# A change to a kernel

A Trainium2 kernel in Tile. Each change is traced through the code before it is run; then its result is given, and at the end why.

## The inputs

From the reference program:

~~~python
D_MODEL = 1024
BATCH = 1
SEQ = 512
DEPTH = 2
N_MIXERS = 2
N_LAYERS_A = (DEPTH + 1) // 2
N_LAYERS_B = DEPTH // 2
A_HEADS = 4
A_QK_DIM = D_MODEL // (2 * A_HEADS)
A_V_DIM = D_MODEL // A_HEADS
A_CHUNK = 128
A_HQ = A_HEADS * A_QK_DIM
A_HV = A_HEADS * A_V_DIM
A_IN_COLS = 2 * A_HQ + 2 * A_HV + 2 * A_HEADS
B_HEADS = 8
B_HEAD_DIM = D_MODEL // (2 * B_HEADS)
B_V_DIM = 2 * B_HEAD_DIM
B_ROT_DIM = B_HEAD_DIM // 4
ROPE_THETA = 500000.0
Q_BLOCK = 128
B_IN_COLS = 3 * D_MODEL
N_EXPERTS = 16
N_GROUPS = 4
EXPERTS_PER_GROUP = N_EXPERTS // N_GROUPS
TOP_K = 2
D_EXPERT = 512
MOE_BLOCK = 128
EPS = 1e-6
kernel_name = "hybrid_mlstm_diffattn_grouped_moe"
_drawn_inputs = setup_inputs
def setup_inputs(seed: int = 0) -> dict:
    key = jax.random.key(seed)
    ks = jax.random.split(key, 24)
    f32 = jnp.float32
    nrm = lambda k, shape, s: jax.random.normal(k, shape, f32) * s
    offs = jax.random.randint(ks[2], (BATCH, 1), 0, 4096, dtype=jnp.int32)
    positions = offs + jnp.arange(SEQ, dtype=jnp.int32)[None, :]
    f_bias = jnp.linspace(3.0, 6.0, A_HEADS, dtype=f32)[None, :] + nrm(ks[8], (N_LAYERS_A, A_HEADS), 0.1)
    i_bias = nrm(ks[9], (N_LAYERS_A, A_HEADS), 0.1)
    return {
        "x": nrm(ks[0], (BATCH, SEQ, D_MODEL), 1.0),
        "c": nrm(ks[1], (BATCH, D_MODEL), 1.0),
        "positions": positions,
        "norm1": 1.0 + nrm(ks[3], (DEPTH, D_MODEL), 0.02),
        "norm2": 1.0 + nrm(ks[4], (DEPTH, D_MODEL), 0.02),
        "w_ada": nrm(ks[5], (DEPTH, D_MODEL, 6 * D_MODEL), 0.5 * D_MODEL ** -0.5),
        "b_ada": nrm(ks[6], (DEPTH, 6 * D_MODEL), 0.02),
        "a_w_in": nrm(ks[7], (N_LAYERS_A, D_MODEL, A_IN_COLS), D_MODEL ** -0.5),
        "a_b_if": jnp.concatenate([i_bias, f_bias], axis=-1),
        "a_h_norm": 1.0 + nrm(ks[10], (N_LAYERS_A, A_HV), 0.02),
        "a_w_out": nrm(ks[11], (N_LAYERS_A, A_HV, D_MODEL), A_HV ** -0.5),
        "b_w_in": nrm(ks[12], (N_LAYERS_B, D_MODEL, B_IN_COLS), D_MODEL ** -0.5),
        "b_q_norm": 1.0 + nrm(ks[13], (N_LAYERS_B, B_HEAD_DIM), 0.02),
        "b_k_norm": 1.0 + nrm(ks[14], (N_LAYERS_B, B_HEAD_DIM), 0.02),
        "b_lam_q1": nrm(ks[15], (N_LAYERS_B, B_HEAD_DIM), 0.1),
        "b_lam_k1": nrm(ks[16], (N_LAYERS_B, B_HEAD_DIM), 0.1),
        "b_lam_q2": nrm(ks[17], (N_LAYERS_B, B_HEAD_DIM), 0.1),
        "b_lam_k2": nrm(ks[18], (N_LAYERS_B, B_HEAD_DIM), 0.1),
        "b_o_norm": 1.0 + nrm(ks[19], (N_LAYERS_B, B_V_DIM), 0.02),
        "b_w_out": nrm(ks[20], (N_LAYERS_B, D_MODEL, D_MODEL), D_MODEL ** -0.5),
        "w_router": nrm(ks[21], (D_MODEL, N_EXPERTS), D_MODEL ** -0.5),
        "router_bias": nrm(ks[22], (N_EXPERTS,), 0.01),
        "moe_w_gu": nrm(ks[23], (DEPTH, N_EXPERTS, D_MODEL, 2 * D_EXPERT), D_MODEL ** -0.5),
        "moe_w_down": nrm(jax.random.fold_in(key, 99), (DEPTH, N_EXPERTS, D_EXPERT, D_MODEL), D_EXPERT ** -0.5),
    }
def setup_inputs(seed=0):
    import zlib
    import numpy as np
    out = dict(_drawn_inputs(seed))
    spreads = {}
    factors = {'norm1': 2.78,
     'a_h_norm': 3.254,
     'b_q_norm': 8.0,
     'b_k_norm': 8.0,
     'b_lam_q1': 2.977,
     'b_lam_k1': 3.399,
     'b_lam_q2': 3.238,
     'b_lam_k2': 4.015,
     'b_o_norm': 5.079}
    for name, (base, spread) in spreads.items():
        noise = np.random.default_rng([zlib.crc32(name.encode()), seed]).standard_normal(out[name].shape)
        drawn = base * np.exp(spread * noise) if base else spread * noise
        out[name] = __import__('jax').numpy.asarray(drawn.astype(out[name].dtype))
    for name, factor in factors.items():
        out[name] = (out[name] * factor).astype(out[name].dtype)
    return out
~~~

## The kernel

This version passes the check below. Parts that the changes do not touch are left out, as marked.

~~~python
import math
from contextlib import ExitStack
from itertools import chain
import numpy as np
import concourse.bass as bass
import concourse.tile as tile
from concourse import mybir
from concourse.bass import ds
from concourse._compat import with_exitstack
F32 = mybir.dt.float32
F32R = mybir.dt.float32r
BF16 = mybir.dt.bfloat16
I32 = mybir.dt.int32
AF = mybir.ActivationFunctionType
ALU = mybir.AluOpType
AX = mybir.AxisListType
PSUM = bass.MemoryType.PSUM
DRAM = bass.MemoryType.DRAM
P = 128
S = 512
D = 1024
NT = S // P
NK = D // P
EPS = 1e-6
NEG = -1e30
AH = 4
ADV = 256
AQK = 512
BH = 8
BHD = 64
ROPE_HALF = 8
ROPE_THETA = 500000.0
NE = 16
EPG = 4
DE = 512
OOB = 1 << 20
N_RAW = 3
N_RAW2 = 7
N_RAW3 = 3
MAGIC = 12582912.0
# ... lines 41 to 44 left out
def trunk(ctx, tc, x, c, positions, norm1, norm2, w_ada, b_ada, a_w_in, a_b_if, a_h_norm, a_w_out,
# ... lines 46 to 48 left out
    V, A, T, G, SP = nc.vector, nc.scalar, nc.tensor, nc.gpsimd, nc.sync
    const = ctx.enter_context(tc.tile_pool(name="const", bufs=1))
    raws = ctx.enter_context(tc.tile_pool(name="raws", bufs=N_RAW))
    wsp = ctx.enter_context(tc.tile_pool(name="wsp", bufs=3))
    small = ctx.enter_context(tc.tile_pool(name="small", bufs=2))
    dram = ctx.enter_context(tc.tile_pool(name="dram", bufs=1, space=DRAM))
    ps_mm = ctx.enter_context(tc.tile_pool(name="ps_mm", bufs=4, space=PSUM))
    ps_y = ctx.enter_context(tc.tile_pool(name="ps_y", bufs=2, space=PSUM))
    ps_t = ctx.enter_context(tc.tile_pool(name="ps_t", bufs=2, space=PSUM))
    def mm_tile(name):
        return ps_mm.tile([P, 512], F32, tag="mm", name=name)
    def y_tile(name):
        return ps_y.tile([P, 512], F32, tag="y", name=name)
    def t_tile(name):
        return ps_t.tile([P, 512], F32, tag="t", name=name)
    queue = []
    clock = [0, 0]
    def later(delay, fn):
        clock[1] += 1
        queue.append((clock[0] + delay * 1.5, clock[1], fn))
    def run_first():
        first = min(queue, key=lambda q: q[:2])
        queue.remove(first)
        first[2]()
    def step(most=2):
        clock[0] += 1
        for _ in range(most):
            if queue and min(q[0] for q in queue) <= clock[0]:
                run_first()
    def drain():
        while queue:
            clock[0] = max(clock[0], min(q[0] for q in queue))
            run_first()
    live = {}
    def take(what, most):
        while live.get(what, 0) >= most:
            run_first()
        live[what] = live.get(what, 0) + 1
    def give(what):
        live[what] -= 1
    xt = []
    for t in range(NT):
        x_t = const.tile([P, D], F32, name=f"x{t}")
        SP.dma_start(x_t, x[0, t * P:(t + 1) * P, :])
        xt.append(x_t)
    jp = const.tile([P, P], F32, name="jp")
    G.iota(jp, pattern=[[1, P]], base=0, channel_multiplier=-1, allow_small_or_imprecise_dtypes=True)
    ident = const.tile([P, P], F32, name="ident")
    V.tensor_scalar(ident, jp, 0.0, None, op0=ALU.is_equal)
    before = const.tile([P, P], BF16, name="before")
    V.tensor_scalar(before, jp, 0.0, None, op0=ALU.is_gt)
    maskT = const.tile([P, P], F32, name="maskT")
    V.tensor_scalar(maskT, jp, 0.0, NEG, op0=ALU.is_lt, op1=ALU.mult)
    maskW = const.tile([P, S], F32, name="maskW")
    V.memset(maskW[:, 0:S - P], 0.0)
    V.tensor_scalar(maskW[:, S - P:], jp, 0.0, NEG, op0=ALU.is_gt, op1=ALU.mult)
    ones_b = const.tile([P, P], BF16, name="ones_b")
    V.memset(ones_b, 1.0)
    ones_f = const.tile([P, P], F32, name="ones_f")
    V.memset(ones_f, 1.0)
    nhalf = const.tile([P, 16], F32, name="nhalf")
    V.memset(nhalf, -0.5)
    upto_f = const.tile([P, P], F32, name="upto_f")
    V.tensor_scalar(upto_f, jp, 0.0, None, op0=ALU.is_ge)
    with tc.tile_pool(name="start", bufs=1) as start:
        vrow = start.tile([P, P], F32, name="vrow")
# ... lines 115 to 117 left out
        vrow2 = start.tile([16, P], F32, name="vrow2")
        A.dma_start(vrow2, norm2.rearrange("l (r p) -> (l r) p", p=P))
        pv = t_tile("pv")
        T.transpose(pv[:, 0:120], vrow[0:120, :], ident[0:120, 0:120])
        T.transpose(pv[:, 128:144], vrow2, ident[0:16, 0:16])
    vcol = const.tile([P, 144], F32, name="vcol")
# ... lines 124 to 128 left out
    cact = const.tile([P, NK], F32, name="cact")
    A.activation(cact, vcol[:, 96:104], AF.Silu)
    wrt = const.tile([P, NK, NE], F32, name="wrt")
    rbias = const.tile([P, NE], F32, name="rbias")
    eidx = const.tile([P, 2, NE], F32, name="eidx")
    left = const.tile([P, EPG, EPG], F32, name="left")
    jidx = const.tile([1, 8, NE], F32, name="jidx")
    val = const.tile([P, NT, 2, 2], I32, name="val")
    marks = const.tile([P, NT, 2, 3], F32, name="marks")
    slot = const.tile([P, P], F32, name="slot")
    lists, h2ds, yds = [], [], []
    for l in range(2):
        lists.append(dram.tile([S * NE, 2], I32, name=f"list{l}"))
        h2ds.append(dram.tile([S, D], F32, name=f"h2d{l}"))
        yds.append(dram.tile([2 * S, D], F32, name=f"yd{l}"))
    def moe_constants():
        fill = room[0].tile([P, P], I32, name="fill")
        G.memset(fill, OOB)
        G.dma_start(wrt, w_router.rearrange("(k p) e -> p k e", p=P))
        G.dma_start(rbias, router_bias.rearrange("(o e) -> o e", o=1).to_broadcast([P, NE]))
        G.iota(eidx, pattern=[[0, 2], [1, NE]], base=0, channel_multiplier=0, allow_small_or_imprecise_dtypes=True)
        G.iota(left, pattern=[[1, EPG], [-1, EPG]], base=0, channel_multiplier=0, allow_small_or_imprecise_dtypes=True)
        V.tensor_scalar(left, left, 0.0, None, op0=ALU.is_gt)
        G.iota(jidx, pattern=[[1, 8], [0, NE]], base=0, channel_multiplier=0, allow_small_or_imprecise_dtypes=True)
        G.iota(val[:, :, :, 0], pattern=[[2 * P, NT], [1, 2]], base=0, channel_multiplier=2)
        G.iota(val[:, :, :, 1], pattern=[[P, NT], [0, 2]], base=0, channel_multiplier=1)
        small_ints = dict(allow_small_or_imprecise_dtypes=True)
        G.iota(marks[:, :, :, 0], pattern=[[1, NT], [0, 2]], base=1, channel_multiplier=0, **small_ints)
        G.iota(marks[:, :, :, 1], pattern=[[0, NT], [1, 2]], base=0, channel_multiplier=2, **small_ints)
        G.iota(marks[:, :, :, 2], pattern=[[0, NT], [0, 2]], base=0, channel_multiplier=1, **small_ints)
        G.iota(slot, pattern=[[1, P]], base=0, channel_multiplier=0, **small_ints)
        for l in range(2):
            G.dma_start(lists[l].rearrange("(p f) two -> p (f two)", p=P), fill)
    def load(src, a, n, name, where=None):
        pool, tag, bufs = where or (raws, "raw", N_RAW)
        raw = pool.tile([P, a, n], F32, tag=tag, name=name, bufs=bufs)
        SP.dma_start(raw, src)
        return raw
    def split(raw, a, n, name):
        hi = wsp.tile([P, a, n], F32R, tag="whi", name=name + "h")
        lo = wsp.tile([P, a, n], F32R, tag="wlo", name=name + "l")
        A.activation(hi, raw, AF.Copy)
        V.tensor_tensor(lo, raw, hi.bitcast(F32), op=ALU.subtract)
        return hi, lo
    def triple(p0, p1, xh, xl, hi, lo, first, last):
        hi, lo = hi.rearrange("p o n -> p (o n)"), lo.rearrange("p o n -> p (o n)")
        T.matmul(p0, xh, hi[:, 0:512], start=first, stop=False)
        T.matmul(p1, xh, hi[:, 512:], start=first, stop=False)
        T.matmul(p0, xh, lo[:, 0:512], start=False, stop=False)
        T.matmul(p1, xh, lo[:, 512:], start=False, stop=False)
        T.matmul(p0, xl, hi[:, 0:512], start=False, stop=last)
        T.matmul(p1, xl, hi[:, 512:], start=False, stop=last)
    wk = lambda w: w.rearrange("(k p) n -> p k n", p=P)
    room = [None, 2, []]
    mod = const.tile([P, 2, 6, NK], F32, name="mod")
    def ada(l, j):
        if room[2]:
            room[2].pop()()
        acc = room[0].tile([P, D], F32, tag="acc", name=f"acc{l}{j}", bufs=room[1])
        for ch in range(4):
# ... lines 189 to 200 left out
    def ada_sums(l, j, acc):
        ps = t_tile(f"psada{l}{j}")
        for k in range(NK):
            T.matmul(ps[:, k:k + 1], acc[:, k * P:(k + 1) * P], ones_f[:, 0:1], start=True, stop=True)
        V.tensor_tensor(mod[:, l, j], ps[:, 0:NK], badc[:, l, j], op=ALU.add)
    def ada_half(l, hf, where):
        accs = []
        for i, j in enumerate((1, 0)):
            acc = room[0].tile([P, D], F32, tag="acc", name=f"acc{l}{j}{hf}", bufs=2)
# ... lines 210 to 221 left out
        def sums():
            ps = t_tile(f"psada{l}{hf}")
            for i in range(2):
                for k in range(4):
                    T.matmul(ps[:, (1 - i) * 4 + k:(1 - i) * 4 + k + 1], accs[i][:, k * P:(k + 1) * P],
                             ones_f[:, 0:1], start=True, stop=True)
            c4 = slice(hf * 4, hf * 4 + 4)
            V.tensor_tensor(mod[:, l, 0:2, c4], ps[:, 0:8].rearrange("p (j k) -> p j k", j=2), badc[:, l, 0:2, c4],
                            op=ALU.add)
        return sums
    def modulation_parts(l):
        for i, j in (((0, 2), (0, 3), (0, 4), (0, 5), (1, 0), (1, 1)), ((1, 2), (1, 3), (1, 4), (1, 5)))[l]:
            yield from ada(i, j)
    def modscale(l, j, nrm, name):
        a = small.tile([P, NK], F32, tag="modscale", name=name, bufs=4)
        V.tensor_scalar(a, mod[:, l, j], 1.0, None, op0=ALU.add)
        V.tensor_tensor(a, a, nrm, op=ALU.mult)
        return a
    def rowbcast(dst, col):
        for hf in range(2):
            ps = t_tile("psrow")
            for k in range(4):
                T.transpose(ps[:, k * P:(k + 1) * P], col[:, hf * 4 + k:hf * 4 + k + 1].to_broadcast([P, P]), ident)
            A.activation(dst[:, hf * 512:(hf + 1) * 512], ps, AF.Copy)
    def rstd_of(src, ncol, count, name):
        r = small.tile([P, ncol], F32, tag=f"rstd{ncol}", name=name, bufs=4)
        V.tensor_scalar(r, src, 1.0 / count, EPS, op0=ALU.mult, op1=ALU.add)
        G.tensor_tensor(r, r, nhalf[:, 0:ncol], op=ALU.pow)
        return r
    def normed(t, xn, name, on=V):
        ss = small.tile([P, 1], F32, tag="ss", name="ss" + name, bufs=4)
        A.activation(xn, xt[t], AF.Square, accum_out=ss)
        r = rstd_of(ss, 1, D, "r" + name)
        if on is A:
            A.activation(xn, xt[t], AF.Copy, scale=r)
        else:
            on.tensor_scalar(xn, xt[t], r, None, op0=ALU.mult)
        return xn
    def normed_T(l, pool):
        xn4 = pool.tile([P, NT, D + 4], F32, tag="xn", name=f"xn4{l}")
        xT = pool.tile([P, NK, S], F32, tag="xnT", name=f"xnT{l}")
# ... lines 263 to 275 left out
    def modulated(l, xT, hhi, hlo, kts=range(NK)):
        k0, k1 = kts[0], kts[-1] + 1
        a1 = small.tile([P, NK], F32, tag="modscale", name=f"a1_{l}{k0}", bufs=4)
        V.tensor_scalar(a1[:, k0:k1], mod[:, l, 1, k0:k1], 1.0, None, op0=ALU.add)
        V.tensor_tensor(a1[:, k0:k1], a1[:, k0:k1], n1c[:, l, k0:k1], op=ALU.mult)
        sh = mod[:, l, 0]
        for kt in kts:
            V.tensor_scalar(xT[:, kt], xT[:, kt], a1[:, kt:kt + 1], sh[:, kt:kt + 1], op0=ALU.mult, op1=ALU.add)
            A.activation(hhi[:, kt], xT[:, kt], AF.Copy)
            V.tensor_tensor(hlo[:, kt], xT[:, kt], hhi[:, kt].bitcast(F32), op=ALU.subtract)
    def rows_to_T(row, t, dhi, dlo, name):
        for hf in range(2):
            ps = t_tile(f"{name}{hf}")
            for k in range(4):
                kt = hf * 4 + k
                T.transpose(ps[:, k * P:(k + 1) * P], row[:, kt * P:(kt + 1) * P], ident)
            pv3 = ps.rearrange("p (k t) -> p k t", k=4)
            dh = dhi[:, hf * 4:hf * 4 + 4, t * P:(t + 1) * P]
            A.activation(dh, pv3, AF.Copy)
            V.tensor_tensor(dlo[:, hf * 4:hf * 4 + 4, t * P:(t + 1) * P], pv3, dh.bitcast(F32), op=ALU.subtract)
    def strip(w, col0, name, mix, n=512):
        a = 1024 // n
        for k0 in range(0, NK, 2 * a):
            raw = load(wk(w[k0 * P:(k0 + 2 * a) * P, col0:col0 + n]), 2 * a, n, f"{name}w{k0}")
            for k in (0, a):
                yield k0 + k, split(raw[:, k:k + a], a, n, f"{name}s{k0 + k}")
                next(mix, None)
    def proj_rows(hhi, hlo, w, col0, evac, name, mix, n=512):
        ps = [mm_tile(f"{name}p{t}")[:, 0:n] for t in range(NT)]
        for kt0, (hi, lo) in strip(w, col0, name, mix, n):
# ... lines 306 to 317 left out
        ps = [mm_tile(f"{name}p{h}") for h in range(4)]
        for kt0, (hi, lo) in strip(w, col0, name, mix):
# ... lines 320 to 329 left out
    def residual(t, n0, ps, grow):
        tmp = small.tile([P, 512], F32, tag="restmp", name="restmp", bufs=1)
        V.tensor_tensor(tmp, ps, grow[:, n0:n0 + 512], op=ALU.mult)
        V.tensor_tensor(xt[t][:, n0:n0 + 512], xt[t][:, n0:n0 + 512], tmp, op=ALU.add)
    def out_proj(l, half, grow, hi, lo, w_out, mods, done):
        ts = (2 * half, 2 * half + 1)
        ps = {(t, n): mm_tile(f"po{l}{t}{n}") for t in ts for n in range(2)}
        parts = {}
        def products(t, kt):
            triple(ps[t, 0], ps[t, 1], hi[:, kt, t * P:(t + 1) * P], lo[:, kt, t * P:(t + 1) * P],
                   *parts[kt], kt == 0, kt == NK - 1)
            if kt == NK - 1:
                for n in range(2):
                    residual(t, n * 512, ps[t, n], grow)
                done(t)
            step()
        for ch in range(4):
# ... lines 347 to 358 left out
    def mlstm(outer, mods):
        w_in = a_w_in[0]
        hhi = outer.tile([P, NK, S], F32R, tag="hhi", name="hhi")
        hlo = outer.tile([P, NK, S], F32R, tag="hlo", name="hlo")
        with ExitStack() as st:
            pool = st.enter_context(tc.tile_pool(name="mls", bufs=1))
# ... lines 365 to 368 left out
            def second_half():
                sums = ada_half(0, 1, ((pool, "h8", 2), (pool, "h8", 2), None, None))
                yield
                sums()
                modulated(0, xT, hhi, hlo, range(4, 8))
                yield
            wg_raw = pool.tile([P, NK, 2 * AH], F32, name="wg_raw")
            G.dma_start(wg_raw, wk(w_in[:, 3072:3080]))
            bif = pool.tile([P, 2 * AH], F32, name="bif")
            G.dma_start(bif, a_b_if[0:1, :].to_broadcast([P, 2 * AH]))
            hn = pool.tile([P, D], F32, name="hn")
            G.dma_start(hn, a_h_norm[0:1, :].to_broadcast([P, D]))
            later(12, moe_constants)
            gt = lambda name: pool.tile([P, NT, AH], F32, name=name)
            NCH = NT * AH
            av, wv, ie, dec, enm, nm, b, bl = (gt(n) for n in ("av", "wv", "ie", "dec", "enm", "nm", "b", "bl"))
            as4 = lambda ps, o: ps[:, o:o + NCH].rearrange("p (t h) -> p t h", t=NT)
            def gates_split():
                wg = pool.tile([P, NK, 4 * AH], F32R, name="wg")
                G.tensor_copy(wg[:, :, 0:8], wg_raw)
                G.tensor_tensor(wg[:, :, 8:16], wg_raw, wg[:, :, 0:8].bitcast(F32), op=ALU.subtract)
                later(8, lambda: gates_logits(wg))
            def gates_logits(wg):
                psg = t_tile("psg")
                for kt in range(NK):
                    T.matmul(psg[0:16], wg[:, kt], hhi[:, kt], start=kt == 0, stop=False)
                    T.matmul(psg[0:16], wg[:, kt], hlo[:, kt], start=False, stop=kt == NK - 1)
                gT = pool.tile([16, S], F32, name="gT")
                A.activation(gT, psg[0:16], AF.Copy)
                later(2, lambda: gates_turn(gT))
            def gates_turn(gT):
# ... lines 400 to 403 left out
                ga = pool.tile([P, NT, 2 * AH], F32, name="ga")
# ... lines 405 to 418 left out
            def gates_sums(ig, lf):
                psb = t_tile("psb")
                lf2 = lf.rearrange("p t h -> p (t h)")
                T.matmul(psb[:, 0:NCH], upto_f, lf2, start=True, stop=True)
                T.matmul(psb[:, NCH:2 * NCH], ones_f, lf2, start=True, stop=True)
                V.tensor_copy(b, as4(psb, 0))
                V.tensor_copy(bl, as4(psb, NCH))
                V.tensor_tensor(av, ig, b, op=ALU.subtract)
                later(3, gates_rows)
            def gates_rows():
                psa = t_tile("psa")
                T.transpose(psa[0:NCH, 0:P], av.rearrange("p t h -> p (t h)"), ident)
                ar = pool.tile([NCH, P], F32, name="ar")
                cm = pool.tile([NCH, P], F32, name="cm")
                V.tensor_copy(ar, psa[0:NCH, 0:P])
                V.tensor_tensor_scan(cm, ar, ar, NEG, op0=ALU.max, op1=ALU.max)
                later(3, lambda: gates_cols(cm))
            def gates_cols(cm):
# ... lines 437 to 440 left out
                mp = pool.tile([P, NT + 1, AH], F32, name="mp")
# ... lines 442 to 457 left out
            qT = pool.tile([P, AH, S], F32, tag="qT", name="qT")
            kT = pool.tile([P, AH, S], F32, tag="kT", name="kT")
# ... lines 460 to 465 left out
            va = pool.tile([P, NT, AH, ADV + 1], F32, tag="xn", name="va")
            V.memset(va[:, :, :, ADV:ADV + 1], 1.0)
            hrows = [pool.tile([P, 2, D], F32, tag="h8", name=f"hrow{q}", bufs=2) for q in range(2)]
            hrow = lambda t: hrows[t // 2][:, t % 2]
            core = pool.tile([P, NK, S], F32, tag="xnT", name="core").rearrange("p k s -> p (k s)")
            W = 2 * (ADV + 1)
# ... lines 472 to 476 left out
            def prep(g, i):
# ... lines 478 to 483 left out
                dT = pool.tile([P, 2, P], F32, tag="dT", name=f"dT{g}{i}", bufs=2)
                V.tensor_tensor(dT, ps[:, 0:2 * P].rearrange("p (h t) -> p h t", h=2),
                                maskT[:, None, :].to_broadcast([P, 2, P]), op=ALU.add)
                if i:
                    qis[g, i] = pool.tile([P, 2, P], F32, tag="qi", name=f"qi{g}{i}", bufs=2)
# ... lines 489 to 495 left out
                sTs[g, i] = pool.tile([P, 2, P], F32, tag="sT", name=f"sT{g}{i}", bufs=3)
                V.tensor_tensor(sTs[g, i], py[:, 0:2 * P].rearrange("p (h t) -> p h t", h=2), dT, op=ALU.mult)
            def kprep(g, i):
                take("kws", 2)
                kw[g, i] = kws[len(kw) % 2]
                ps = t_tile(f"k{g}{i}")
                for n in range(2):
                    T.transpose(ps[:, n * P:(n + 1) * P], kT[:, 2 * g + n, cs[i]], ident)
                for n in range(2):
                    V.tensor_scalar(kw[g, i][:, n], ps[:, n * P:(n + 1) * P], wv[:, i, 2 * g + n:2 * g + n + 1], None,
                                    op0=ALU.mult)
            def numer(g, i):
# ... lines 508 to 515 left out
                r = pool.tile([P, 2], F32, tag="r2", name=f"r2{g}{i}", bufs=2)
# ... lines 517 to 520 left out
                ss = pool.tile([P, 2], F32, tag="ss2", name=f"ss2{g}{i}", bufs=2)
                for n in range(2):
                    junk = pool.tile([P, ADV], BF16, tag="jk", name=f"jk{i}{n}", bufs=1)
# ... lines 524 to 528 left out
                gate(g, i)
            def gate(g, i):
                ready[g, i] = ready.get((g, i), 0) + 1
                if ready[g, i] == 2:
                    hr = hrow(i)[:, g * 512:(g + 1) * 512].rearrange("p (h d) -> p h d", h=2)
                    V.tensor_tensor(hr, hr, nums[i][:, :, 0:ADV], op=ALU.mult)
            def update(g, i):
                give("kws")
                for n in range(2):
                    h = 2 * g + n
                    pn = y_tile(f"c{i}{h}")
                    T.matmul(pn[:, 0:ADV + 1], kw[g, i][:, n], va[:, i, h], start=True, stop=True)
                    if i == 0:
                        V.tensor_copy(cst[:, h], pn[:, 0:ADV + 1])
                    else:
                        V.scalar_tensor_tensor(cst[:, h], cst[:, h], dec[:, i, h:h + 1], pn[:, 0:ADV + 1],
                                               op0=ALU.mult, op1=ALU.add)
            def pair(g):
                for i in range(NT):
                    later(1 + 4 * i, lambda i=i: prep(g, i))
                    later(5 + 4 * i, lambda i=i: numer(g, i))
                    if i < NT - 1:
                        later(2 + 4 * i, lambda i=i: kprep(g, i))
                        later(6 + 4 * i, lambda i=i: update(g, i))
            def evac_v(t, ps, s):
                A.activation(va[:, t, 2 * s:2 * s + 2, 0:ADV], ps.rearrange("p (h d) -> p h d", h=2), AF.Copy)
            def evac_o(t, ps, s):
                hr = hrow(t)[:, s * 512:(s + 1) * 512]
                A.activation(hr, ps, AF.Sigmoid)
                V.tensor_tensor(hr, hr, hn[:, s * 512:(s + 1) * 512], op=ALU.mult)
                gate(s, t)
# ... lines 560 to 569 left out
            h2hi = outer.tile([P, NK, S], F32R, tag="hhi", name="h2hi")
            h2lo = outer.tile([P, NK, S], F32R, tag="hlo", name="h2lo")
# ... lines 572 to 578 left out
    def rope_tables(pool):
        pos_i = pool.tile([P, NT], I32, name="pos_i")
        G.dma_start(pos_i, positions[0, :].rearrange("(t p) -> p t", p=P))
        pos = pool.tile([P, NT], F32, name="pos")
        V.tensor_copy(pos, pos_i)
        freq = pool.tile([P, ROPE_HALF], F32, name="freq")
# ... lines 585 to 587 left out
        ang, n, r, q = (pool.tile(shape, F32, name=nm) for nm in ("ang", "nturn", "rem", "quad"))
# ... lines 589 to 601 left out
    def attention(outer, mods):
# ... lines 603 to 605 left out
        hhi = outer.tile([P, NK, S], F32R, tag="hhi", name="hhi1")
        hlo = outer.tile([P, NK, S], F32R, tag="hlo", name="hlo1")
        with ExitStack() as st:
            pool = st.enter_context(tc.tile_pool(name="att", bufs=1))
# ... lines 610 to 612 left out
            lamv = pool.tile([P, 4, BHD], F32, name="lamv")
            for i, v in enumerate((b_lam_q1, b_lam_k1, b_lam_q2, b_lam_k2)):
                G.dma_start(lamv[:, i], v[0:1, :].to_broadcast([P, BHD]))
            lam2 = pool.tile([P, 2], F32, name="lam2")
            nlam = pool.tile([P, 1], F32, name="nlam")
# ... lines 618 to 623 left out
            onr = pool.tile([P, 1], F32, name="onr")
# ... lines 625 to 627 left out
            for nm, w in (("q", b_q_norm), ("k", b_k_norm)):
                wr = pool.tile([P, R2], F32, name=f"wr{nm}")
                G.dma_start(wr, w[0:1, 0:R2].to_broadcast([P, R2]))
                wc = pool.tile([P, 1], F32, name=f"wc{nm}")
# ... lines 632 to 634 left out
                tab = pool.tile([P, NT, 2 * R2], F32, name=f"tab{nm}")
# ... lines 636 to 643 left out
            qT = pool.tile([P, BH, S], F32, tag="xnT", name="qTb")
            kT = pool.tile([P, BH, S], F32, name="kTb")
            v = pool.tile([P, NT, D + 4], F32, tag="xn", name="vb")
            orow = [pool.tile([P, BH, P], F32, name=f"orow{j}") for j in range(NT)]
            oss = pool.tile([P, NT, BH], F32, name="oss")
            pending = [BH] * NT
            def evac_qk(t, ps, dst, tab, wc, h0, nh):
                ng, n = 2 * nh, nh * P
                take("qrow", 4)
                row = pool.tile([P, 512], F32, tag="qrow", name="qrow", bufs=4)[:, 0:n]
                sq = pool.tile([P, 512], F32, tag="p1", name="qsq", bufs=3)[:, 0:n]
                ss = pool.tile([P, 8], F32, tag="qss", name="qss", bufs=3)[:, 0:ng]
# ... lines 656 to 661 left out
                rot = pool.tile([P, 8, R2], F32, tag="rot", name="rot", bufs=2)[:, 0:ng]
# ... lines 663 to 667 left out
                def turn():
                    give("qrow")
                    pt = t_tile("qkT")[:, 0:n]
                    for h in range(nh):
                        T.transpose(pt[:, h * P:(h + 1) * P], row[:, h * P:(h + 1) * P], ident)
                    A.activation(dst[:, h0:h0 + nh, t * P:(t + 1) * P], pt.rearrange("p (h t) -> p h t", h=nh),
                                 AF.Copy, scale=wc)
                later(6, turn)
            def scores(j, h):
# ... lines 677 to 680 left out
                mx = pool.tile([P, 6], F32, tag="mx", name=f"mx{j}{h}", bufs=4)
                for cc in range(2):
# ... lines 683 to 686 left out
                    p = pool.tile([P, S], F32, tag=f"p{cc}", name=f"p{j}{h}{cc}", bufs=3)
# ... lines 688 to 699 left out
            def probs_T(j, h, p0, mx):
                take("aT", 2)
                give("p0")
                n = (j + 1) * P
                pt = t_tile(f"aT{j}{h}")
                for kb in range(j + 1):
                    T.transpose(pt[:, kb * P:(kb + 1) * P], p0[:, kb * P:(kb + 1) * P], ident)
                aT = pool.tile([P, S], F32, tag="aT", name=f"aTs{j}{h}", bufs=2)
                A.activation(aT[:, 0:n], pt[:, 0:n], AF.Copy)
                later(2, lambda: values(j, h, aT, mx))
            def values(j, h, aT, mx):
# ... lines 711 to 717 left out
                junk = pool.tile([P, P], BF16, tag="ojk", name="ojk")
# ... lines 719 to 722 left out
            def heads(js, hs, gap):
                for n, (j, h) in enumerate((j, h) for j in js for h in hs):
                    later(1 + gap * n, lambda j=j, h=h: scores(j, h))
# ... lines 726 to 734 left out
            ohi = outer.tile([P, NK, S], F32R, tag="hhi", name="ohi")
            olo = outer.tile([P, NK, S], F32R, tag="hlo", name="olo")
            def heads_to_T(j):
                r = rstd_of(oss[:, j], BH, P, f"ors{j}")
                V.tensor_tensor(orow[j], orow[j], r[:, :, None].to_broadcast([P, BH, P]), op=ALU.mult)
                later(3, lambda: heads_turn(j))
            def heads_turn(j):
                for hf in range(2):
# ... lines 743 to 747 left out
                    o32 = pool.tile([P, S], F32, tag="aT", name="o32", bufs=2)
# ... lines 749 to 759 left out
    def ranks(pool, dst, v, n):
        shape = [P, n, EPG, EPG]
        other, own = v[:, :, None, :].to_broadcast(shape), v[:, :, :, None].to_broadcast(shape)
        gt, eq = (pool.tile(shape, F32, tag=f"{nm}{n}", name=nm, bufs=1) for nm in ("gt", "eq"))
        V.tensor_tensor(eq, other, own, op=ALU.is_equal)
        V.tensor_tensor(gt, other, own, op=ALU.is_gt)
        V.tensor_tensor(eq, eq, left[:, None].to_broadcast(shape), op=ALU.mult)
        V.tensor_tensor(gt, gt, eq, op=ALU.add)
        V.tensor_reduce(dst, gt, axis=AX.X, op=ALU.add)
    def route(l, ahead, pool, h2d, lst_d):
        arow, srow = (pool.tile([P, D], F32, name=n) for n in ("arow", "srow"))
        rowbcast(arow, modscale(l, 4, n2c[:, l], f"a2_{l}"))
        rowbcast(srow, mod[:, l, 3])
        gw = ahead.tile([P, 2, NT], F32, name="gw")
        lst = ahead.tile([P, NE, 2], I32, name="lst")
        count = ahead.tile([1, NE], F32, name="count")
        eid = ahead.tile([P, 2, NT], F32, name="eid")
        pk = ahead.tile([P, 2, NT], F32, name="pk")
        ohb = pool.tile([P, NT, NE], BF16, name="ohb")
        xgs = [ahead.tile([P, D], F32, name=f"xg{i}") for i in range(2)]
        psr, psl = {}, []
        g4 = lambda v: v.rearrange("p t (g e) -> p (t g) e", e=EPG)
        def tile_done(t):
            h2 = pool.tile([P, D], F32, name=f"h2{t}") if t < 2 else xgs[t - 2]
            normed(t, h2, f"e{l}{t}", A)
            on = G if t < 2 else V
            on.tensor_tensor(h2, h2, arow, op=ALU.mult)
            on.tensor_tensor(h2, h2, srow, op=ALU.add)
            later(2, lambda: turn(t, h2))
        def turn(t, h2):
            h2T = pool.tile([P, NK, P], F32, tag="h2T", name=f"h2T{t}", bufs=2)
# ... lines 791 to 801 left out
        def logits(t, h2T):
            if t % 2 == 0:
                psr[t // 2] = y_tile(f"psr{t}")
            o = psr[t // 2][:, (t % 2) * NE:(t % 2 + 1) * NE]
            for kt in range(NK):
                T.matmul(o, h2T[:, kt], wrt[:, kt], start=kt == 0, stop=kt == NK - 1)
            if t % 2:
                choose(t // 2)
        def choose(q):
            r3 = lambda n: pool.tile([P, 2, NE], F32, tag=n, name=n, bufs=2)
# ... lines 812 to 816 left out
            gs = pool.tile([P, 2, 4], F32, tag="gs", name="gs", bufs=2)
            grk = pool.tile([P, 2, 4], F32, tag="grk", name="grk", bufs=2)
# ... lines 819 to 826 left out
        def place(q, sc, ohs, tmp):
# ... lines 828 to 840 left out
            for k, oh in enumerate(ohs):
                told = pool.tile([P, 2, 3, NE], BF16, tag="told", name="told", bufs=2)
# ... lines 843 to 846 left out
                for n in range(2):
                    hot = pool.tile([P, P], BF16, tag="hot", name="hot", bufs=4)
# ... lines 849 to 854 left out
            rt = pool.tile([P, 2], F32, tag="rt", name="rt", bufs=2)
# ... lines 856 to 865 left out
        def fill_list(ps):
            ls = pool.tile([P, 3, NE], F32, name="ls")
            le = pool.tile([P, NE], F32, name="le")
            lf = pool.tile([P, NE, 2], F32, name="lf")
            V.tensor_copy(ls, ps[:, 0:3 * NE].rearrange("p (c e) -> p c e", c=3))
            V.tensor_scalar(le, ls[:, 0], 0.0, float(OOB), op0=ALU.is_equal, op1=ALU.mult)
            for i, n in enumerate((2 * P, P)):
                V.scalar_tensor_tensor(lf[:, :, i], ls[:, 0], float(n), ls[:, 1 + i], op0=ALU.mult, op1=ALU.add)
                V.scalar_tensor_tensor(lf[:, :, i], lf[:, :, i], float(-n), le, op0=ALU.add, op1=ALU.add)
            V.tensor_copy(lst, lf)
        def fill_lists():
            dst_f = ahead.tile([P, 2, NT], F32, name="dst_f")
            dst = ahead.tile([P, 2, NT], I32, name="dst")
            V.scalar_tensor_tensor(dst_f, pk, float(NE), eid, op0=ALU.mult, op1=ALU.add)
            V.tensor_copy(dst, dst_f)
            scat = []
            for t in range(NT):
                for k in range(2):
                    si = G.indirect_dma_start(
                        out=lst_d[:, :], out_offset=bass.IndirectOffsetOnAxis(ap=dst[:, k, t:t + 1], axis=0),
                        in_=val[:, t, k], in_offset=None)
                    for o in scat:
                        tc.declare_no_dep(si.ins, o.ins, reason="each assignment has a slot of its own")
                    scat.append(si)
        return tile_done, xgs, gw, lst, count, fill_lists
    def overflow_blocks(pool, count):
        nb = pool.tile([1, NE], F32, name="nb")
        cum = pool.tile([1, NE], F32, name="cum")
        gt = pool.tile([1, NE], F32, name="gt")
        V.tensor_scalar(nb, count, float(P), None, op0=ALU.is_gt)
        for q in (2, 3):
            V.tensor_scalar(gt, count, float(q * P), None, op0=ALU.is_gt)
            V.tensor_tensor(nb, nb, gt, op=ALU.add)
        V.tensor_tensor_scan(cum, ones_f[0:1, 0:NE], nb, 0.0, op0=ALU.mult, op1=ALU.add)
        le = pool.tile([1, 8, NE], F32, name="le")
        V.tensor_tensor(le, cum[:, None, :].to_broadcast([1, 8, NE]), jidx, op=ALU.is_le)
        eb = pool.tile([1, 2, 8], F32, name="eb")
        V.tensor_reduce(eb[:, 0], le, axis=AX.X, op=ALU.add)
        V.tensor_tensor(le, le, nb[:, None, :].to_broadcast([1, 8, NE]), op=ALU.mult)
        V.tensor_reduce(eb[:, 1], le, axis=AX.X, op=ALU.add)
        V.scalar_tensor_tensor(eb[:, 1], eb[:, 1], -1.0, jidx[:, :, 0], op0=ALU.mult, op1=ALU.add)
        V.tensor_scalar(eb[:, 1], eb[:, 1], 1.0, None, op0=ALU.add)
        ebi = pool.tile([1, 17], I32, name="ebi")
        V.tensor_copy(ebi[:, 0:16], eb.rearrange("p a b -> p (a b)"))
        V.tensor_copy(ebi[:, 16:17], cum[:, NE - 1:NE])
        return ebi
    def moe(l, pool, ahead, far, grow, xgs, gw, lst, count, fill_lists):
        h2d, yd, lst_d = h2ds[l], yds[l], lists[l]
        turn = [0]
        def where():
            i = turn[0] % (N_RAW + N_RAW2 + N_RAW3)
            turn[0] += 1
            return None if i in (1, 4, 7) else (far, "raw3", N_RAW3) if i >= N_RAW + N_RAW2 else (ahead, "raw2", N_RAW2)
        def gather_T(itok, xg, nm):
            G.indirect_dma_start(out=xg, out_offset=None, in_=h2d[:, :],
                                 in_offset=bass.IndirectOffsetOnAxis(ap=itok, axis=0),
                                 bounds_check=S - 1, oob_is_err=False)
            xhi = pool.tile([P, NK, P], F32R, tag="xhi", name="xhi" + nm, bufs=2)
            xlo = pool.tile([P, NK, P], F32R, tag="xlo", name="xlo" + nm, bufs=2)
            rows_to_T(xg, 0, xhi, xlo, "xT" + nm)
            return xhi, xlo, mm_tile("pg" + nm), mm_tile("pu" + nm)
        def gate_up(state, gu, chunks, nm):
            xhi, xlo, pg, pu = state
            for ch in chunks:
                raw = load(gu(ch), 2, D, f"gu{nm}{ch}", where())
                for k in range(2):
                    kt = ch * 2 + k
                    hi, lo = split(raw[:, k:k + 1], 1, D, f"gus{nm}{kt}")
                    triple(pg, pu, xhi[:, kt], xlo[:, kt], hi, lo, kt == 0, kt == NK - 1)
        def activate(state, nm):
            _, _, pg, pu = state
            act = pool.tile([P, DE], F32, tag="act", name="act" + nm, bufs=2)
            A.activation(act, pg, AF.Silu)
            V.tensor_tensor(act, act, pu, op=ALU.mult)
            return act
        def act_T(act, nm):
            ahi = pool.tile([P, 4, P], F32R, tag="ahi", name="ahi" + nm, bufs=2)
            alo = pool.tile([P, 4, P], F32R, tag="alo", name="alo" + nm, bufs=2)
            ps = t_tile("aT" + nm)
            for k in range(4):
                T.transpose(ps[:, k * P:(k + 1) * P], act[:, k * P:(k + 1) * P], ident)
            pv3 = ps.rearrange("p (k t) -> p k t", k=4)
            A.activation(ahi, pv3, AF.Copy)
            V.tensor_tensor(alo, pv3, ahi.bitcast(F32), op=ALU.subtract)
            return ahi, alo
        def project_down(ahi, alo, down, irow, nm):
            py = [y_tile("py0" + nm), y_tile("py1" + nm)]
            for ch in range(2):
                raw = load(down(ch), 2, D, f"dn{nm}{ch}", where())
                for k in range(2):
                    kt = ch * 2 + k
                    hi, lo = split(raw[:, k:k + 1], 1, D, f"dns{nm}{kt}")
                    triple(py[0], py[1], ahi[:, kt], alo[:, kt], hi, lo, kt == 0, kt == 3)
            yo = pool.tile([P, D], F32, tag="yo", name="yo" + nm, bufs=2)
            for n in range(2):
                A.activation(yo[:, n * 512:(n + 1) * 512], py[n], AF.Copy)
            G.tensor_tensor(yo, yo, grow, op=ALU.mult)
            return G.indirect_dma_start(out=yd[:, :], out_offset=bass.IndirectOffsetOnAxis(ap=irow, axis=0),
                                        in_=yo, in_offset=None, bounds_check=2 * S - 1, oob_is_err=False)
        def gu_of(e):
            return lambda ch: wk(moe_w_gu[l, e, ch * 256:(ch + 1) * 256, :])
        def down_of(e):
            return lambda ch: wk(moe_w_down[l, e, ch * 256:(ch + 1) * 256, :])
        scat = []
        cur = gather_T(lst[:, 0, 1:2], xgs[0], "e0")
        gate_up(cur, gu_of(0), (0, 1), "e0")
        for e in range(NE):
            nxt = gather_T(lst[:, e + 1, 1:2], xgs[(e + 1) % 2], f"e{e + 1}") if e + 1 < NE else None
            gate_up(cur, gu_of(e), (2, 3), f"e{e}")
            act = activate(cur, f"e{e}")
            if nxt:
                gate_up(nxt, gu_of(e + 1), (0,), f"e{e + 1}")
            aT = act_T(act, f"e{e}")
            if nxt:
                gate_up(nxt, gu_of(e + 1), (1,), f"e{e + 1}")
            si = project_down(*aT, down_of(e), lst[:, e, 0:1], f"e{e}")
            for o in scat:
                tc.declare_no_dep(si.ins, o.ins, reason="each assignment has a row of its own")
            scat.append(si)
            cur = nxt
            if e == 0:
                fill_lists()
                ebi = overflow_blocks(pool, count)
        nblk = nc.values_load(ebi[0:1, 16:17], min_val=0, max_val=7)
        lov = pool.tile([P, 2], I32, name="lov")
        blk = lst_d.rearrange("(b s e) two -> b s e two", b=NT, e=NE)
        with tc.For_i(0, nblk, 1) as j:
            er = SP.value_load(ebi[0:1, ds(j, 1)], min_val=0, max_val=NE - 1)
            br = SP.value_load(ebi[0:1, ds(j + 8, 1)], min_val=1, max_val=NT - 1)
            SP.dma_start(lov, blk[ds(br, 1), :, ds(er, 1), :].rearrange("b s e two -> (b s e) two"))
            cur = gather_T(lov[:, 1:2], xgs[0], "o")
            gate_up(cur, lambda ch: wk(moe_w_gu[l, ds(er, 1), ch * 256:(ch + 1) * 256, :].rearrange(
                "o k n -> (o k) n")), (0, 1, 2, 3), "o")
            project_down(*act_T(activate(cur, "o"), "o"),
                         lambda ch: wk(moe_w_down[l, ds(er, 1), ch * 256:(ch + 1) * 256, :].rearrange(
                             "o k n -> (o k) n")), lov[:, 0:1], "o")
        for t in range(NT):
            yk = raws.tile([P, 2, D], F32, tag="raw", name=f"yk{t}")
            SP.dma_start(yk, yd[t * 2 * P:(t + 1) * 2 * P, :].rearrange("(p k) d -> p k d", k=2))
            for k in range(2):
                A.activation(yk[:, k], yk[:, k], AF.Copy, scale=gw[:, k, t:t + 1])
                V.tensor_tensor(xt[t], xt[t], yk[:, k], op=ALU.add)
            if l == 1:
                SP.dma_start(out[0, t * P:(t + 1) * P, :], xt[t])
    def dump():
        for t in range(NT):
            SP.dma_start(out[0, t * P:(t + 1) * P, :], xt[t])
    def layer(l, w_out, st):
        with tc.tile_pool(name=f"outer{l}", bufs=1, side="right") as outer:
            grow = lambda: outer.tile([P, D], F32, tag="grow", name=f"grow{l}")
            mods = modulation_parts(l)
            mixer = (mlstm, attention)[l](outer, mods)
            hi, lo = next(mixer)
            g1 = grow()
            rowbcast(g1, mod[:, l, 2])
            todo = []
            out_proj(l, 0, g1, hi, lo, w_out, mods, todo.append)
            for _ in chain(mods, mixer):
                pass
            while room[2]:
                room[2].pop()()
            ahead = st.enter_context(tc.tile_pool(name=f"ahead{l}", bufs=1))
            gm = ahead.tile([P, D], F32, name="growm")
            rowbcast(gm, mod[:, l, 5])
            with tc.tile_pool(name=f"rt{l}", bufs=1, side="right") as pool:
# ... lines 1031 to 1035 left out
        if upto > 2 * l + 1:
            pool = st.enter_context(tc.tile_pool(name=f"moe{l}", bufs=1))
            far = st.enter_context(tc.tile_pool(name=f"far{l}", bufs=1, side="right"))
# ... lines 1039 to 1046 left out
_INS = ['x', 'c', 'positions', 'norm1', 'norm2', 'w_ada', 'b_ada', 'a_w_in', 'a_b_if', 'a_h_norm', 'a_w_out',
        'b_w_in', 'b_q_norm', 'b_k_norm', 'b_lam_q1', 'b_lam_k1', 'b_lam_q2', 'b_lam_k2', 'b_o_norm', 'b_w_out',
        'w_router', 'router_bias', 'moe_w_gu', 'moe_w_down']
_OUTS = [((1, 512, 1024), 'float32')]
def kernel(**inputs):
# ... lines 1052 to 1055 left out
    for name in _INS:
        a = np.ascontiguousarray(inputs[name])
        arrays[f"in_{name}_dram"] = a
        args.append(nc.dram_tensor(f"in_{name}_dram", a.shape, mybir.dt.from_np(a.dtype), kind="ExternalInput").ap())
    for i, (shape, dtype) in enumerate(_OUTS):
        dt = mybir.dt.from_np(np.dtype(dtype))
        args.append(nc.dram_tensor(f"out_{i}_dram", shape, dt, kind="ExternalOutput").ap())
# ... lines 1063 to 1068 left out
~~~

## The check

Each version is built for the chip and then run in the instruction-level simulator with its race detector on. The run must end, and the outputs must be finite and agree with the reference within bounds. A version can fail by a data race, a semaphore race, a deadlock, NaN or inf, wrong values, a read of memory that it has not written, or a refusal by the build. The simulator fills memory that was never written with NaN and refuses most reads of bytes that still belong to an earlier tile. Tile gives a tile its slot at its first write; tiles of one tag take their slots in the order in which the code first writes them, while other ready work may be reordered; a deadlock over slots is found when the kernel is built. The race detector takes semaphore waits and drains, with what follows from them, as order. Queue order serves between TensorE's matmuls and transposes, except in the row-tile case below; on another engine it does not order a compute instruction's write after an earlier compute instruction's read, whatever the distance. It also counts as data races, when nothing orders them, two engines on one PSUM bank and 32-partition quadrant, reads included; two matmuls from different row tiles of one tiling mode into one bank and quadrant; and two Pool instructions in which different Q7 cores both read or both write the same 16 partitions, the cores being counted from each operand's start partition. A wait on an engine's compute instruction covers its earlier compute instructions. Most reads of SBUF or PSUM bytes last written under another tensor's name are refused, padding included.

## Change 1, to the kernel above

~~~diff
--- before.py
+++ after.py
@@ -136,11 +136,12 @@
     val = const.tile([P, NT, 2, 2], I32, name="val")
     marks = const.tile([P, NT, 2, 3], F32, name="marks")
     slot = const.tile([P, P], F32, name="slot")
-    lists, h2ds, yds = [], [], []
+    lists, h2ds, yds, gwds = [], [], [], []
     for l in range(2):
         lists.append(dram.tile([S * NE, 2], I32, name=f"list{l}"))
         h2ds.append(dram.tile([S, D], F32, name=f"h2d{l}"))
         yds.append(dram.tile([2 * S, D], F32, name=f"yd{l}"))
+        gwds.append(dram.tile([2 * S, 1], F32, name=f"gwd{l}"))
     def moe_constants():
         fill = room[0].tile([P, P], I32, name="fill")
         G.memset(fill, OOB)
@@ -910,7 +911,7 @@
         V.tensor_copy(ebi[:, 16:17], cum[:, NE - 1:NE])
         return ebi
     def moe(l, pool, ahead, far, grow, xgs, gw, lst, count, fill_lists):
-        h2d, yd, lst_d = h2ds[l], yds[l], lists[l]
+        h2d, yd, gwd, lst_d = h2ds[l], yds[l], gwds[l], lists[l]
         turn = [0]
         def where():
             i = turn[0] % (N_RAW + N_RAW2 + N_RAW3)
@@ -948,7 +949,7 @@
             A.activation(ahi, pv3, AF.Copy)
             V.tensor_tensor(alo, pv3, ahi.bitcast(F32), op=ALU.subtract)
             return ahi, alo
-        def project_down(ahi, alo, down, irow, nm):
+        def project_down(ahi, alo, down, nm):
             py = [y_tile("py0" + nm), y_tile("py1" + nm)]
             for ch in range(2):
                 raw = load(down(ch), 2, D, f"dn{nm}{ch}", where())
@@ -956,17 +957,72 @@
                     kt = ch * 2 + k
                     hi, lo = split(raw[:, k:k + 1], 1, D, f"dns{nm}{kt}")
                     triple(py[0], py[1], ahi[:, kt], alo[:, kt], hi, lo, kt == 0, kt == 3)
-            yo = pool.tile([P, D], F32, tag="yo", name="yo" + nm, bufs=2)
+            return py
+        def yo_tile(nm):
+            return pool.tile([P, D], F32, tag="yo", name="yo" + nm, bufs=2)
+        def scatter(yo, irow):
+            si = G.indirect_dma_start(out=yd[:, :], out_offset=bass.IndirectOffsetOnAxis(ap=irow, axis=0),
+                                      in_=yo, in_offset=None, bounds_check=2 * S - 1, oob_is_err=False)
+            for o in scattered:
+                tc.declare_no_dep(si.ins, o.ins, reason="each assignment has a row of its own")
+            return si
+        def prepare(rows, nm):
+            zero = yo_tile("z" + nm)
+            G.memset(zero, 0.0)
+            si = scatter(zero, rows[:, 0:1])
+            gate = pool.tile([P, 1], F32, tag="gate", name="gate" + nm, bufs=2)
+            G.memset(gate, 0.0)
+            G.indirect_dma_start(out=gate, out_offset=None, in_=gwd[:, :],
+                                 in_offset=bass.IndirectOffsetOnAxis(ap=rows[:, 0:1], axis=0),
+                                 bounds_check=2 * S - 1, oob_is_err=False)
+            tok = pool.tile([P, 1], F32, tag="tok", name="tok" + nm, bufs=2)
+            V.tensor_copy(tok, rows[:, 1:2])
+            sel = pool.tile([P, NT, P], F32R, tag="sel", name="sel" + nm, bufs=1)
+            for t in range(NT):
+                V.tensor_scalar(sel[:, t], slot, float(t * P), tok, op0=ALU.add, op1=ALU.is_equal)
+            return si, gate, sel
+        def add_to_tokens(py, gate, sel, nm, bank):
+            yo = yo_tile(nm)
             for n in range(2):
-                A.activation(yo[:, n * 512:(n + 1) * 512], py[n], AF.Copy)
-            G.tensor_tensor(yo, yo, grow, op=ALU.mult)
-            return G.indirect_dma_start(out=yd[:, :], out_offset=bass.IndirectOffsetOnAxis(ap=irow, axis=0),
-                                        in_=yo, in_offset=None, bounds_check=2 * S - 1, oob_is_err=False)
+                V.scalar_tensor_tensor(yo[:, n * 512:(n + 1) * 512], py[n], gate, grow[:, n * 512:(n + 1) * 512],
+                                       op0=ALU.mult, op1=ALU.mult)
+            hi, lo = split(yo[:, None, :], 1, D, "yos" + nm)
+            for t in range(NT):
+                for n in range(2):
+                    cols = slice(n * 512, (n + 1) * 512)
+                    ps = bank(f"pc{nm}{t}{n}")
+                    T.matmul(ps, sel[:, t], hi[:, 0, cols], start=True, stop=False)
+                    T.matmul(ps, sel[:, t], lo[:, 0, cols], start=False, stop=True)
+                    V.tensor_tensor(xt[t][:, cols], xt[t][:, cols], ps, op=ALU.add)
         def gu_of(e):
             return lambda ch: wk(moe_w_gu[l, e, ch * 256:(ch + 1) * 256, :])
         def down_of(e):
             return lambda ch: wk(moe_w_down[l, e, ch * 256:(ch + 1) * 256, :])
-        scat = []
+        def overflow():
+            ebi = overflow_blocks(pool, count)
+            nblk = nc.values_load(ebi[0:1, 16:17], min_val=0, max_val=7)
+            lov = pool.tile([P, 2], I32, name="lov")
+            blk = lst_d.rearrange("(b s e) two -> b s e two", b=NT, e=NE)
+            with tc.For_i(0, nblk, 1) as j:
+                er = SP.value_load(ebi[0:1, ds(j, 1)], min_val=0, max_val=NE - 1)
+                br = SP.value_load(ebi[0:1, ds(j + 8, 1)], min_val=1, max_val=NT - 1)
+                SP.dma_start(lov, blk[ds(br, 1), :, ds(er, 1), :].rearrange("b s e two -> (b s e) two"))
+                _, gate, sel = prepare(lov, "o")
+                cur = gather_T(lov[:, 1:2], xgs[0], "o")
+                gate_up(cur, lambda ch: wk(moe_w_gu[l, ds(er, 1), ch * 256:(ch + 1) * 256, :].rearrange(
+                    "o k n -> (o k) n")), (0, 1, 2, 3), "o")
+                py = project_down(*act_T(activate(cur, "o"), "o"),
+                                  lambda ch: wk(moe_w_down[l, ds(er, 1), ch * 256:(ch + 1) * 256, :].rearrange(
+                                      "o k n -> (o k) n")), "o")
+                add_to_tokens(py, gate, sel, "o", t_tile)
+        def combine():
+            for t in range(NT):
+                yk = raws.tile([P, 2, D], F32, tag="raw", name=f"yk{t}")
+                SP.dma_start(yk, yd[t * 2 * P:(t + 1) * 2 * P, :].rearrange("(p k) d -> p k d", k=2))
+                for k in range(2):
+                    A.activation(yk[:, k], yk[:, k], AF.Copy, scale=gw[:, k, t:t + 1])
+                    V.tensor_tensor(xt[t], xt[t], yk[:, k], op=ALU.add)
+        scattered = []
         cur = gather_T(lst[:, 0, 1:2], xgs[0], "e0")
         gate_up(cur, gu_of(0), (0, 1), "e0")
         for e in range(NE):
@@ -978,34 +1034,27 @@
             aT = act_T(act, f"e{e}")
             if nxt:
                 gate_up(nxt, gu_of(e + 1), (1,), f"e{e + 1}")
-            si = project_down(*aT, down_of(e), lst[:, e, 0:1], f"e{e}")
-            for o in scat:
-                tc.declare_no_dep(si.ins, o.ins, reason="each assignment has a row of its own")
-            scat.append(si)
+            py = project_down(*aT, down_of(e), f"e{e}")
+            if nxt:
+                yo = yo_tile(f"e{e}")
+                for n in range(2):
+                    A.activation(yo[:, n * 512:(n + 1) * 512], py[n], AF.Copy)
+                G.tensor_tensor(yo, yo, grow, op=ALU.mult)
+                scattered.append(scatter(yo, lst[:, e, 0:1]))
+            else:
+                add_to_tokens(py, gate, sel, f"e{e}", mm_tile)
             cur = nxt
             if e == 0:
+                G.dma_start(gwd.rearrange("(t p k) o -> p k (t o)", t=NT, k=2), gw)
                 fill_lists()
-                ebi = overflow_blocks(pool, count)
-        nblk = nc.values_load(ebi[0:1, 16:17], min_val=0, max_val=7)
-        lov = pool.tile([P, 2], I32, name="lov")
-        blk = lst_d.rearrange("(b s e) two -> b s e two", b=NT, e=NE)
-        with tc.For_i(0, nblk, 1) as j:
-            er = SP.value_load(ebi[0:1, ds(j, 1)], min_val=0, max_val=NE - 1)
-            br = SP.value_load(ebi[0:1, ds(j + 8, 1)], min_val=1, max_val=NT - 1)
-            SP.dma_start(lov, blk[ds(br, 1), :, ds(er, 1), :].rearrange("b s e two -> (b s e) two"))
-            cur = gather_T(lov[:, 1:2], xgs[0], "o")
-            gate_up(cur, lambda ch: wk(moe_w_gu[l, ds(er, 1), ch * 256:(ch + 1) * 256, :].rearrange(
-                "o k n -> (o k) n")), (0, 1, 2, 3), "o")
-            project_down(*act_T(activate(cur, "o"), "o"),
-                         lambda ch: wk(moe_w_down[l, ds(er, 1), ch * 256:(ch + 1) * 256, :].rearrange(
-                             "o k n -> (o k) n")), lov[:, 0:1], "o")
-        for t in range(NT):
-            yk = raws.tile([P, 2, D], F32, tag="raw", name=f"yk{t}")
-            SP.dma_start(yk, yd[t * 2 * P:(t + 1) * 2 * P, :].rearrange("(p k) d -> p k d", k=2))
-            for k in range(2):
-                A.activation(yk[:, k], yk[:, k], AF.Copy, scale=gw[:, k, t:t + 1])
-                V.tensor_tensor(xt[t], xt[t], yk[:, k], op=ALU.add)
-            if l == 1:
+            if e == 1:
+                overflow()
+                si, gate, sel = prepare(lst[:, NE - 1], f"e{NE - 1}")
+                scattered.append(si)
+            if e == NE - 2:
+                combine()
+        if l == 1:
+            for t in range(NT):
                 SP.dma_start(out[0, t * P:(t + 1) * P, :], xt[t])
     def dump():
         for t in range(NT):
~~~

### Trace

1. Hunks in order.
- A DRAM tile `gwd{l}` of [1024, 1] F32 per layer.
- `project_down` loses `irow` and returns `py` (tag "y", 2 banks).
- `yo_tile`, `scatter`: tag "yo", bufs 2, with `declare_no_dep` against `scattered`.
- `prepare`: a zero tile (tag "yo") scattered to `yd`; `gate` gathered from `gwd`; `tok`; `sel` [P, 4, P] F32R, bufs 1.
- `add_to_tokens`: a "yo" tile, one `split` ("whi", "wlo"), 8 PSUM tiles from `bank`, adds into `xt`.
- `overflow` (the `For_i`, now with `t_tile`) and `combine` become functions.
- Main loop: `gwd` written at e = 0; `overflow()` and `prepare` for expert 15 at e = 1; `combine()` at e = 14; `add_to_tokens` at e = 15; stores last.

2. Layout of `gwd`. `val[:, :, :, 0]` has pattern `[[2 * P, NT], [1, 2]]` with multiplier 2, so a row is 256t + 2p + k. The rearrange "(t p k) o" gives the same row. The gate gathered by `rows[:, 0:1]` is therefore `gw[p, k, t]`, and all 1024 rows are written at e = 0, before the first gather at e = 1. The last dim steps 256 elements, so the transfer is 1024 single-element descriptors. The Trainium skill ("DMA: Bandwidth & Descriptors") says such a dim lowers to one descriptor per element. The printed `positions[0, :].rearrange("(t p) -> p t", p=P)` load is also element-wise on G, at 512 elements. The builder's limit is not printed, so a small risk stays.

3. Are all `yd` rows written before `combine()`? At e = 14 the scatters of experts 0 to 14 have been traced, since `scattered.append` precedes `if e == NE - 2`. Rows in expert 15's first block get zeros from `prepare(lst[:, NE - 1], ...)`. Overflow rows get zeros from `prepare(lov, "o")`. Each of the 1024 assignments falls in one of these three sets, and zero times `gw` adds nothing. The reads in `combine` follow those writes through Tile's tracking of `yd`; `declare_no_dep` is only between scatters. The scatter inside the loop gets no-dependency marks against scatters 0 and 1, and its rows are disjoint from theirs. Coverage holds.

4. Empty slots. `fill_list` puts `OOB` = 1048576 in both columns where `ls[:, 0]` is 0. The `gate` gather skips those rows, and `G.memset(gate, 0.0)` leaves 0 there. `tok` = 1048576.0 is exact in fp32 and equals no `slot + t * P` in 0..511, so that row of `sel` is 0. A zero in `sel` times NaN would still be NaN, so `yo` must be finite. The skipped rows of `xgs[i]` hold either normed rows from `tile_done` (t = 2, 3 write all of both tiles) or earlier gathers. These are finite, and `yo` is 0 there.

5. The matmul. `sel[:, t]` is [slot p, token j], equal to 1 where j + 128t = tok[p]. `sel.T @ hi` puts slot p's row on token j. Both operands are F32R, 0 and 1 are exact, and hi + lo restores `yo`. Each `ps` is its own bank with `start=True` first. `scalar_tensor_tensor` has one PSUM input `py[n]`, a pointer scalar `gate` and an SBUF input `grow`, all from partition 0. The Trainium skill ("PSUM — Partial Sum Buffer") allows VectorE one PSUM tensor input. The add of `ps` to `xt[t]` also has one. The operands are legal.

6. Does the earlier loop disturb data in flight? At e = 1, `nxt` is expert 2, gathered into `xgs[0]` and already transposed into `xhi`/`xlo` of e2. The loop's gather into `xgs[0]` comes after those reads as a tracked overwrite. `xt` is not read by the experts, which gather from `h2d`, so adding to it early only changes the order of the sum. `lst_d` is filled at e = 0, before the loop's read.

7. Slots live across the loop, which now sits after `cur = nxt` at e = 1.
- Tag "mm", 4 slots: pg/pu of e1 end at `activate`. pg/pu of e2 have had chunks 0 and 1 written and wait for `gate_up(cur, gu_of(e), (2, 3), ...)` after the loop. They hold 2 slots, and the loop's "pgo" and "puo" take the other 2: 4 of 4. The open groups of e2 keep their written-bits because `start=True` in the loop hits other banks.
- Tags "xhi" and "xlo", 2 slots: e2 holds one and "o" takes the one e1 freed: 2 of 2.
- Tag "y": py of e1 was released after the two copies, and the loop takes both slots.
- Tag "t", 2 slots: the "xTo" pair, "aTo", then eight "pco" tiles, each read by its add before the one two later is written.
- Tag "yo": e0 and e1 end at their scatters. "zo" and "yoo" take both slots in the loop.
- Tags "whi"/"wlo", 3 slots: 12 splits plus "yoso", each consumed in order.

Every count fits on trip 0, on a middle trip and on the last, since the body's tiles begin and end within a trip. There is no spare slot in "mm" or "xhi". A deadlock would need a later tile of those tags written before the loop, and e3's tiles come after "o" in first-write order.

8. `sel` with one slot. "selo" ends in the loop. "sele15" is written after the loop and held until e = 15, with no other "sel" tile in between. "gatee15" likewise takes one of 2 slots, and "ze15" ends at its scatter. These close.

9. Tail. At e = 14, `combine` takes four "raw" tiles from 3 slots, each freed by its adds, which need only the scatters up to e14. The load for e15 chunk 2 is written later in code and waits behind them. No scatter up to e14 depends on that load, so no cycle forms. At e = 15, `nxt` is None, pg/pu of e15 end at `activate`, and the eight "pce15" tiles rotate over the 4 "mm" slots. `gate` and `sel` are bound from e = 1. The stores follow the last adds.

10. Space. New in pool `moe{l}`, per partition: `sel` 4·128·4 = 2048 bytes, plus `gate` and `tok` at 2 padded slots each. The growth is a little over 2 KiB. The total is not formed here.

11. Neighbours. `G.memset` followed by a G-issued DMA on the same tile is a tracked dependency, for both `zero` and `gate`. `V.tensor_copy(tok, ...)` feeds `tok` as a pointer scalar, a same-engine read after write for which Tile generates the wait. The removed block carried only the `scat` marks, which `scatter` now makes.

12. Weighing. No certain fault appears in the printed lines. The possible ones, in order of meeting: a build refusal over the added 2 KiB or the strided `gwd` write; then a slot deadlock around the loop, where "mm" and "xhi" are exactly full. The riskiest new access is `combine()` reading `yd` before expert 15 has run, closed by `si = scatter(zero, rows[:, 0:1])` in `prepare`. The forecast is a pass.

Verdict before the run: it passes the check (chance of passing: 62 in 100).

### Result

The version passed the check.

## Why change 1 passed

A near version deadlocked:

~~~text
DeadlockException: Deadlock detected!
Tile dne40_3726 (needed by I-3727, InstDMACopy from kernel.py::166) is waiting for a slot of tag 'raw3' of pool 'far0' (bufs=3); all of that tag's slots are held by dne20_3378, dne21_3400, gue31_3354.
Tile selo_3044 (needed by I-3001, BassTileLoopBlock from kernel.py::1006) is waiting for a slot of tag 'sel' of pool 'moe0' (bufs=1); all of that tag's slots are held by sele15_2961.
If the tiles on a line above must be live at the same time, raise bufs= for their tag or give some of them another tag.
  line 1112, in kernel: with tile.TileContext(nc, schedule_with_timeline_sim=True) as tc:
~~~

From that version to this one:

~~~diff
--- before.py
+++ after.py
@@ -982,5 +982,5 @@
                 V.tensor_scalar(sel[:, t], slot, float(t * P), tok, op0=ALU.add, op1=ALU.is_equal)
             return si, gate, sel
-        def add_to_tokens(py, gate, sel, nm):
+        def add_to_tokens(py, gate, sel, nm, bank):
             yo = yo_tile(nm)
             for n in range(2):
@@ -991,5 +991,5 @@
                 for n in range(2):
                     cols = slice(n * 512, (n + 1) * 512)
-                    ps = mm_tile(f"pc{nm}{t}{n}")
+                    ps = bank(f"pc{nm}{t}{n}")
                     T.matmul(ps, sel[:, t], hi[:, 0, cols], start=True, stop=False)
                     T.matmul(ps, sel[:, t], lo[:, 0, cols], start=False, stop=True)
@@ -1015,5 +1015,5 @@
                                   lambda ch: wk(moe_w_down[l, ds(er, 1), ch * 256:(ch + 1) * 256, :].rearrange(
                                       "o k n -> (o k) n")), "o")
-                add_to_tokens(py, gate, sel, "o")
+                add_to_tokens(py, gate, sel, "o", t_tile)
         def combine():
             for t in range(NT):
@@ -1043,5 +1043,5 @@
                 scattered.append(scatter(yo, lst[:, e, 0:1]))
             else:
-                add_to_tokens(py, gate, sel, f"e{e}")
+                add_to_tokens(py, gate, sel, f"e{e}", mm_tile)
             cur = nxt
             if e == 0:
@@ -1049,7 +1049,7 @@
                 fill_lists()
             if e == 1:
+                overflow()
                 si, gate, sel = prepare(lst[:, NE - 1], f"e{NE - 1}")
                 scattered.append(si)
-                overflow()
             if e == NE - 2:
                 combine()
~~~

The tightest place is tag "sel", with `bufs=1`. Two tiles per layer use it: "selo" in the loop and "sele15", which lives from e = 1 until `add_to_tokens` at e = 15.

The rule comes from the message: tiles that must be live together need as many slots of their tag. It lists selo as needed by the `BassTileLoopBlock` itself.

In the near version `prepare(lst[:, NE - 1], ...)` stood before `overflow()`. sele15 took the only slot, the loop could not start, and expert 15 comes after the loop: "selo_3044 ... held by sele15_2961". The "raw3" line is likely a consequence: dne20, dne21 and gue31 are loads traced after the loop, whose readers stood behind it.

Here `overflow()` comes first, so selo is released when the loop ends and sele15 then takes the slot.

Whether the `t_tile` argument matters too is not shown. It keeps the eight "pco" tiles off tag "mm", where expert 2's open pg/pu leave the loop two of four slots. The message does not name "mm", and no run with only the order changed is shown.

On a chip. No chip run of this version is shown, and a pass in the simulator leaves that open.

The trace in hindsight. Step 4 has false values: `fill_list` adds `float(-n)` as well as `le`, so an empty slot of `lst` holds `OOB` - 256 = 1048320 and `OOB` - 128 = 1048448, and `tok` for expert 15 is 1048448.0 there; only the unfilled rows of `lst_d`, read through `lov`, hold `OOB` itself. These values are still past the bounds checks and match no token, so its conclusion stands. Step 8 decided it: selo ends with the loop before sele15 is written. Step 7's counts recount correctly: "mm" 2 + 2 of 4, "xhi" 1 + 1 of 2, and 8 + 4 splits. Step 12 ranked the `yd` read riskiest and looked to "mm" and "xhi" for a deadlock, while the near version failed on "sel". The pass settles, for the build and the simulator, the 2048 bytes of `sel`, the strided `gwd` write and the full tags. Step 2's limit was not printed, and step 10 formed no total; step 7 assumed slots turn over within a trip.

To carry over. When a dynamic loop is moved into the middle of a pipeline, count for each tag used in its body the slots held by tiles written before the loop and read after it. Where the body writes a tile of its own in a tag with `bufs=1`, the long-lived tile of that tag must be first written only after the loop, or `bufs=` be raised, or one of the two be given another tag.
